# A change to a kernel

A Trainium2 kernel in Tile. Each change is traced through the code before it is run; then its result is given, and at the end why.

## The inputs

From the reference program:

~~~python
D_MODEL = 2048
BATCH = 1
SEQ = 512
DEPTH = 1
GRID_W = 64
MIX_WIDTH = D_MODEL
MLA_HEADS = 8
MLA_NOPE = 128
MLA_ROPE = 64
MLA_V = 128
MLA_Q_RANK = 512
MLA_KV_RANK = 256
ROPE_THETA = 10000.0
NA_HEADS = 8
NA_HEAD_DIM = 128
NA_ROWS_MAX = 8
NA_COLS = 16
D_FF = 4 * D_MODEL
Q_BLOCK = 128
NORM_EPS = 1e-6
MLA_WIDTH = MLA_HEADS * MLA_V
NA_WIDTH = NA_HEADS * NA_HEAD_DIM
MLA_QK = MLA_NOPE + MLA_ROPE
IN_COLS = MLA_Q_RANK + MLA_KV_RANK + MLA_ROPE + 3 * NA_WIDTH
kernel_name = "hybrid_mla_natten_sqrelu_block"
_drawn_inputs = setup_inputs
def setup_inputs(seed: int = 0) -> dict:
    key = jax.random.key(seed)
    ks = jax.random.split(key, 20)
    f32 = jnp.float32
    def nrm(k, shape, scale):
        return jax.random.normal(k, shape, f32) * scale
    def gain(k, n):
        return 1.0 + 0.02 * jax.random.normal(k, (DEPTH, n), f32)
    return {
        "x": jax.random.normal(ks[0], (BATCH, SEQ, D_MODEL), f32),
        "attn_norm_g": gain(ks[1], D_MODEL),
        "w_in": nrm(ks[2], (DEPTH, D_MODEL, IN_COLS), D_MODEL ** -0.5),
        "q_norm_g": gain(ks[3], MLA_Q_RANK),
        "w_uq": nrm(ks[4], (DEPTH, MLA_Q_RANK, MLA_HEADS * MLA_QK), MLA_Q_RANK ** -0.5),
        "kv_norm_g": gain(ks[5], MLA_KV_RANK),
        "w_ukv": nrm(ks[6], (DEPTH, MLA_KV_RANK, MLA_HEADS * (MLA_NOPE + MLA_V)), MLA_KV_RANK ** -0.5),
        "na_rpb": nrm(ks[7], (DEPTH, NA_HEADS, 2 * NA_ROWS_MAX - 1, 2 * NA_COLS - 1), 0.5),
        "mla_out_norm_g": gain(ks[8], MLA_WIDTH),
        "na_out_norm_g": gain(ks[9], NA_WIDTH),
        "w_out": nrm(ks[10], (DEPTH, MIX_WIDTH, D_MODEL), MIX_WIDTH ** -0.5),
        "mlp_norm_g": gain(ks[11], D_MODEL),
        "w_ff1": nrm(ks[12], (DEPTH, D_MODEL, D_FF), D_MODEL ** -0.5),
        "w_ff2": nrm(ks[13], (DEPTH, D_FF, D_MODEL), (1.5 * D_FF) ** -0.5),
        "final_norm_g": 1.0 + 0.02 * jax.random.normal(ks[14], (D_MODEL,), f32),
    }
def setup_inputs(seed=0):
    import zlib
    import numpy as np
    out = dict(_drawn_inputs(seed))
    spreads = {}
    factors = {'q_norm_g': 5.861,
     'kv_norm_g': 3.314,
     'mla_out_norm_g': 5.713,
     'na_out_norm_g': 5.424,
     'mlp_norm_g': 4.31,
     'final_norm_g': 2.8}
    for name, (base, spread) in spreads.items():
        noise = np.random.default_rng([zlib.crc32(name.encode()), seed]).standard_normal(out[name].shape)
        drawn = base * np.exp(spread * noise) if base else spread * noise
        out[name] = __import__('jax').numpy.asarray(drawn.astype(out[name].dtype))
    for name, factor in factors.items():
        out[name] = (out[name] * factor).astype(out[name].dtype)
    return out
~~~

## The kernel

This version passes the check below. Parts that the changes do not touch are left out, as marked.

~~~python
from contextlib import ExitStack
import numpy as np
import concourse.bass as bass
import concourse.tile as tile
from concourse import mybir
from concourse.masks import make_identity
from concourse._compat import with_exitstack
F32 = mybir.dt.float32
F32R = mybir.dt.float32r
AF = mybir.ActivationFunctionType
ALU = mybir.AluOpType
AX = mybir.AxisListType
PSUM = bass.MemoryType.PSUM
P = 128
D = 2048
S = 512
NM = S // P
DFF = 8192
QR, KVR, RP = 512, 256, 64
NCC = QR + KVR + RP
H = 8
# ... lines 22 to 24 left out
NA_SCALE = 128 ** -0.5
UNIT = 1024
CH = [512] + [1024] * 7 + [512]
NSP = 3
G_MLP, G_Q, G_KV, G_A, G_N, G_IN, G_END = 0, 16, 20, 22, 30, 38, 54
@with_exitstack
def block_kernel(ctx, tc, x, xT, w_c, w_ckv, w_qkv, w_uqn, w_uqr, w_ukv, rpb, gcols, w_out, w_ff1, w_ff2, w_ff2s, g_fin,
# ... lines 32 to 35 left out
    def open_pool(name, bufs=1, **kw):
        e = ExitStack()
        p = e.enter_context(tc.tile_pool(name=name, bufs=bufs, **kw))
        stacks[name] = e
        return p
    def close_pool(name):
        stacks.pop(name).close()
    const = open_pool("const", side="left")
    wp = open_pool("wp", side="left")
    ps_mm = open_pool("ps_mm", space=PSUM)
    ps_ax = open_pool("ps_ax", space=PSUM)
    def mmt(name):
        return ps_mm.tile([P, 512], F32, name=name, tag="mm", bufs=4)
    def sct(name):
        return ps_ax.tile([P, 512], F32, name=name, tag="sc", bufs=2)
    def trt(name):
        return ps_ax.tile([P, 512], F32, name=name, tag="tr", bufs=1)
    def pvt(name):
        return ps_ax.tile([P, 512], F32, name=name, tag="pv", bufs=1)
    def raw_unit(src, name):
        n = src.shape[-1]
        raw = wp.tile([P, UNIT], F32, name=name + "r", tag="raw", bufs=3)
        nc.sync.dma_start(out=raw[:, :n], in_=src)
        return raw[:, :n]
    def unit_bufs(name):
        return [wp.tile([P, UNIT], F32R, name=f"{name}{t}", tag=t, bufs=4) for t in ("hi", "lo")]
    def unit(src, k, name):
        raw = raw_unit(src, name)
        n = src.shape[-1]
        u = [t[:, :n] for t in unit_bufs(name)]
        split(u[0], u[1], raw)
        return [t.rearrange("p (k n) -> p k n", k=k) for t in u]
    def split(hi, lo, src, scale=None):
        if scale is None:
            nc.scalar.copy(hi, src)
            nc.vector.tensor_tensor(out=lo, in0=src, in1=hi.bitcast(F32), op=ALU.subtract)
        else:
            nc.scalar.activation(hi, src, AF.Copy, scale=scale)
            nc.vector.scalar_tensor_tensor(out=lo, in0=src, scalar=scale, in1=hi.bitcast(F32),
                                           op0=ALU.mult, op1=ALU.subtract)
    def mm3(ps, a, b, first, last):
        (ah, al), (bh, bl) = a, b
        nc.tensor.matmul(ps, ah, bh, start=first, stop=False)
        nc.tensor.matmul(ps, ah, bl, start=False, stop=False)
        nc.tensor.matmul(ps, al, bh, start=False, stop=last)
    def scaled_copy(i, dst, src, scale):
        if i % 2 == 0:
            nc.scalar.activation(dst, src, AF.Copy, scale=scale)
        else:
            nc.vector.tensor_scalar(out=dst, in0=src, scalar1=scale, scalar2=None, op0=ALU.mult)
    def pair(u, k, cs_):
        return tuple(t[:, k, cs_] for t in u)
    ident = const.tile([P, P], F32, name="ident")
    make_identity(nc, ident)
    nhalf = const.tile([P, 4], F32, name="nhalf")
    nc.gpsimd.memset(nhalf, -0.5)
    ones = const.tile([P, P], F32, name="ones")
    nc.gpsimd.memset(ones, 1.0)
    gc = const.tile([P, G_END], F32, name="gc")
    nc.scalar.dma_start(out=gc, in_=gcols)
    css = const.tile([P, 2, NM, RP // 2], F32, name="css")
    stat = const.tile([P, 96], F32, name="stat")
    def rstd(dst, ss, n, cnt):
        nc.vector.tensor_scalar(out=dst, in0=ss, scalar1=1.0 / n, scalar2=EPS, op0=ALU.mult, op1=ALU.add)
        nc.gpsimd.tensor_tensor(out=dst, in0=dst, in1=nhalf[:, :cnt], op=ALU.pow)
    HR = RP // 2
    KH = KD // 2
    SQ_, RQ_, SX, RX, SP, SS_ = 8, 12, 40, 4, 64, 68
    hpool = open_pool("hpool", side="right")
    AT = [[hpool.tile([P, 3, 256], F32R, name=f"AT{k}_{j}") for j in range(2)] for k in range(KH)]
    AS = [[hpool.tile([P, 4, 256], F32R, name=f"AS{k}_{j}") for j in range(2)] for k in range(KH)]
    lat = open_pool("lat", side="left")
    cn = lat.tile([P, NM, QR], F32, name="cn")
    ckn = lat.tile([P, NM, KVR + RP], F32, name="ckn")
# ... lines 110 to 140 stand in the diff
        TT(a12, a12, a11, ALU.subtract)
# ... lines 142 to 155 stand in the diff
        if pend is not None:
            sums(*pend)
# ... lines 158 to 171 stand in the diff
    sums(*pend)
    nc.scalar.dma_start(out=css, in_=cs)
# ... lines 174 to 188 stand in the diff
    g_d = tc.dram_tile([8, H, 47, 8], F32, name="g_d")
    b_d = tc.dram_tile([P, H, 256], F32, name="b_d")
    cq_d = tc.dram_tile([P, NM, QR], F32, name="cq_d")
    ckv_d = tc.dram_tile([P, NM, KVR], F32, name="ckv_d")
    kr_d = tc.dram_tile([P, NM, 2 * RP], F32, name="kr_d")
    q_d, k_d, v_d = ([tc.dram_tile([P, 1024], F32, name=f"{t}_d{p}") for p in range(4)] for t in "qkv")
    for qr in range(8):
        nc.gpsimd.dma_start(out=g_d[qr], in_=rpb[:, :, 7 - qr:15 - qr])
    for ql in range(16):
        nc.gpsimd.dma_start(out=b_d[ql * 8:(ql + 1) * 8],
                            in_=g_d[:, :, 15 - ql:47 - ql, :].rearrange("q h c r -> q h (c r)"))
    def opB(nm, src):
# ... lines 201 to 207 stand in the diff
                bh, bl = (t[:, kk] for t in bop)
                kw = dict(skip_group_check=True)
# ... lines 210 to 223 stand in the diff
        TT(v[0][:, :256], PY, m1, ALU.add)
        nc.scalar.copy(u2, PX)
        prod(PZ, "s1", opB(f"ot1{nm}", b11), True)
        nc.scalar.copy(z5, PZ)
        TT(b12, b22, b12, ALU.subtract)
        prod(PX, "s3", opB(f"ot3{nm}", b12), False)
        TT(v[1][:, 256:], PX, z5, ALU.add)
        prod(PZ, "s4", opB(f"ob22{nm}", b22), False)
        TT(v[1][:, :256], PZ, u2, ALU.add)
        TT(t2, b21, t2, ALU.subtract)
        prod(PX, "a22", opB(f"ot4{nm}", t2), False)
        return PX
# ... lines 236 to 242 stand in the diff
    def latents():
        for m in range(NM):
            nc.scalar.activation(jk, cn[:, m], AF.Square, accum_out=stat[:, SQ_ + m:SQ_ + m + 1])
        rstd(stat[:, RQ_:RQ_ + NM], stat[:, SQ_:SQ_ + NM], QR, NM)
        for m in range(NM):
            nc.scalar.activation(cn[:, m], cn[:, m], AF.Copy, scale=stat[:, RQ_ + m:RQ_ + m + 1])
        for m in range(NM):
            nc.scalar.activation(jk[:, :KVR], ckn[:, m, :KVR], AF.Square, accum_out=stat[:, 16 + m:17 + m])
        rstd(stat[:, 20:24], stat[:, 16:20], KVR, NM)
        for m in range(NM):
            c = ckn[:, m, :KVR]
            nc.scalar.activation(c, c, AF.Copy, scale=stat[:, 20 + m:21 + m])
        kt_ = jk.rearrange("p (j m r) -> p j m r", j=4, m=NM)
        x1, x2 = ckn[:, :, KVR:KVR + HR], ckn[:, :, KVR + HR:]
        for j, (a, f) in enumerate(((x1, css[:, 0]), (x2, css[:, 1]), (x1, css[:, 1]), (x2, css[:, 0]))):
            nc.vector.tensor_tensor(out=kt_[:, j], in0=a, in1=f, op=ALU.mult)
        nc.vector.tensor_tensor(out=krd[:, :, 0, :HR], in0=kt_[:, 0], in1=kt_[:, 1], op=ALU.subtract)
        nc.vector.tensor_tensor(out=krd[:, :, 0, HR:], in0=kt_[:, 2], in1=kt_[:, 3], op=ALU.add)
        nc.scalar.copy(krd[:, :, 1], krd[:, :, 0])
# ... lines 262 to 268 stand in the diff
        for nh in range(2):
            for kh in range(2):
                src = w_qkv[kh, 2 * i + nh]
                if nh == 0:
                    b.append(raw_unit(src, f"nb{kh}{nm}"))
                else:
                    t = nap.tile([P, UNIT], F32, name=f"nb{kh}1{nm}", tag="b1", bufs=2)
                    nc.sync.dma_start(out=t, in_=src)
                    b.append(t)
        def tile(t, w):
# ... lines 279 to 291 stand in the diff
            for g in range(2):
                t = sct(f"vt{p}_{g}").rearrange("p (m h d) -> p m h d", m=2, h=2)
                for mm in range(2):
                    m = 2 * g + mm
                    for h in range(2):
                        nc.tensor.transpose(t[:, mm, h], v[h][:, m * P:(m + 1) * P], ident)
                for mm in range(2):
                    m = 2 * g + mm
# ... lines 300 to 307 stand in the diff
    ssn = na.tile([P, S], F32, name="ssn")
    pbs = [na.tile([P, w], F32, name=f"pb{i}") for i, w in enumerate((256, 384, 384, 256))]
    nc.gpsimd.memset(pbs[0][:, 192:], 0.0)
    nc.gpsimd.memset(pbs[3][:, :64], 0.0)
    for i in (1, 2):
        nc.gpsimd.memset(pbs[i][:, :64], 0.0)
        nc.gpsimd.memset(pbs[i][:, 320:], 0.0)
    doff = (0, 64, 64, 64)
    k0s = (0, 64, 192, 320)
    nks = (192, 256, 256, 192)
    bvar = (0, 1, 1, 2)
# ... lines 319 to 325 stand in the diff
        nc.sync.dma_start(out=qT, in_=q_d[p][:, h2 * S:(h2 + 1) * S])
        nc.sync.dma_start(out=kT, in_=k_d[p][:, h2 * S:(h2 + 1) * S])
        nc.sync.dma_start(out=vn, in_=v_d[p].rearrange("p (m d) -> p m d", m=NM)[:, :, h2 * P:(h2 + 1) * P])
        bt = na.tile([P, 256], F32, name=f"bt{h}", tag="bt", bufs=1)
        nc.sync.dma_start(out=bt, in_=b_d[:, h, :])
# ... lines 331 to 360 stand in the diff
        nc.scalar.activation(og, po, AF.Copy, scale=gc[:, goff + h:goff + h + 1])
        if h == 0:
            nc.scalar.activation(ss, po, AF.Square)
        else:
            nc.scalar.activation(sq, po, AF.Square)
            nc.gpsimd.tensor_tensor(out=ss, in0=ss, in1=sq, op=ALU.add)
        nc.scalar.dma_start(out=dst[h * P:(h + 1) * P, :], in_=og)
    def token_rstd(ss, col, name):
        t = trt(name)
        for m in range(NM):
            nc.tensor.matmul(t[:, m:m + 1], ss[:, m * P:(m + 1) * P], ones[:, :1], start=True, stop=True)
# ... lines 372 to 385 stand in the diff
    qst = [qsp.tile([P, S], F32R, name=f"qst{h}") for h in range(H)]
    krh = qsp.tile([P, S], F32R, name="krh")
# ... lines 388 to 454 stand in the diff
        uq = unit(w_uqn[0, p], 4, f"wq{p}")
        return uq, unit(w_ukv[0, p], 2, f"wk{p}")
    def mla_qk(h, uq, u):
        h2 = h % 2
        pq = mmt(f"mq{h}")
        for k in range(4):
            mm3(pq, pair(uq, k, slice(h2 * P, (h2 + 1) * P)), tuple(c[:, k] for c in cq), k == 0, k == 3)
        qq = [att.tile([P, S], F32R, name=f"mqs{h}_{j}", tag=f"mq{j}", bufs=2) for j in range(2)]
        split(qq[0], qq[1], pq)
        pk = mmt(f"mk{h}")
        for k in range(2):
            mm3(pk, pair(u, k, slice(h2 * 256, h2 * 256 + 128)), tuple(c[:, k] for c in ckv), k == 0, k == 1)
        kk = [att.tile([P, S], F32R, name=f"mks{h}_{j}", tag=f"mk{j}", bufs=2) for j in range(2)]
        split(kk[0], kk[1], pk)
        return qq, kk
    def mla_v(p, u):
        v = [att.tile([P, NM, 256], F32R, name=f"mv{p}_{j}", tag=f"mv{j}", bufs=2) for j in range(2)]
        for m in range(NM):
            pv_ = mmt(f"mvp{p}_{m}")
            for k in range(2):
                mm3(pv_[:, :256].rearrange("p (h c) -> p h c", h=2), tuple(c[:, k, m * P:(m + 1) * P] for c in ckv),
                    tuple(t[:, k].rearrange("p (h c) -> p h c", h=2)[:, :, 128:] for t in u), k == 0, k == 1)
            split(v[0][:, m], v[1][:, m], pv_[:, :256])
        return v
    def mla_attn(p, h2, q, k, v):
        h = 2 * p + h2
        po = pvt(f"mo{h}")
        for half in range(2):
            pT = [att.tile([P, NM, 256], F32R, name=f"mpt{h}_{half}_{j}", tag=f"mpt{j}", bufs=2) for j in range(2)]
            for qh in range(2):
                i = 2 * half + qh
                isl = slice(i * P, (i + 1) * P)
                sp = sct(f"ms{h}_{i}")
                mm3(sp, tuple(t[:, isl] for t in q), k, True, False)
                nc.tensor.matmul(sp, qst[h][:, isl], krh, start=False, stop=False)
                nc.tensor.matmul(sp, qst[h][:RP, isl], krl, start=False, stop=True)
                st = att.tile([P, 4], F32, name=f"mst{h}_{i}", tag="mst", bufs=6)
                nc.vector.reduce_max(out=st[:, 0:1], in_=sp, axis=AX.X)
                nc.vector.tensor_scalar(out=st[:, 1:2], in0=st[:, 0:1], scalar1=-MLA_SCALE, scalar2=None, op0=ALU.mult)
                pb = att.tile([P, S], F32, name=f"mp{h}_{i}", tag="mp", bufs=3)
                nc.scalar.activation(pb, sp, AF.Exp, bias=st[:, 1:2], scale=MLA_SCALE, accum_out=st[:, 2:3])
                nc.vector.reciprocal(out=st[:, 3:4], in_=st[:, 2:3])
                nc.vector.tensor_scalar(out=pb, in0=pb, scalar1=st[:, 3:4], scalar2=None, op0=ALU.mult)
                t = trt(f"mt{h}_{i}")
                for b in range(NM):
                    nc.tensor.transpose(t[:, b * P:(b + 1) * P], pb[:, b * P:(b + 1) * P], ident)
                tv = t.rearrange("p (k n) -> p k n", k=NM)
                split(pT[0][:, :, qh * P:(qh + 1) * P], pT[1][:, :, qh * P:(qh + 1) * P], tv)
# ... lines 503 to 509 stand in the diff
        if h % 2 == 0:
            wts[p] = mla_weights(p)
        qks[h] = mla_qk(h, *wts[p])
# ... lines 513 to 520 stand in the diff
    def iot(name):
        return [iop.tile([P, UNIT], F32R, name=f"{name}_{j}", tag=f"io{j}", bufs=4) for j in range(2)]
    def load_T(src, i, name):
        t = [v.rearrange("p (k n) -> p k n", k=2) for v in iot(f"{name}{i}")]
        raw = wp.tile([P, UNIT], F32, name=f"{name}{i}r", tag="raw", bufs=3)
        rv = raw.rearrange("p (k n) -> p k n", k=2)
        nc.sync.dma_start(out=rv, in_=src.rearrange("(h p) n -> p h n", p=P)[:, 2 * i:2 * i + 2, :])
        split(t[0], t[1], rv)
        return t
    def out_half(aT, koff, n, evac, after=None, before=None):
        ps = [mmt(f"wo{koff}_{n}_{m}") for m in range(NM)]
        for g in range(4):
            u = unit(w_out[koff // 2 + g, n], 2, f"wo{koff}_{n}_{g}")
            for j in range(2):
                k = 2 * g + j
                for m in range(NM):
                    mm3(ps[m], tuple(t[:, j, m * P:(m + 1) * P] for t in aT[g]), pair(u, j, slice(0, 512)), k == 0, k == H - 1)
            if after is not None:
                after(g)
        if before is not None:
            before()
        for m in range(NM):
            evac(m, ps[m])
    aT = []
    X = []
    nT = [load_T(n_d, i, "nT") for i in range(4)]
    def load_X(n):
        for m in range(NM):
            nc.sync.dma_start(out=X[n][m], in_=x[m * P:(m + 1) * P, n * 512:(n + 1) * 512])
    def swap_pools():
        token_rstd(ssa, RA, "ra")
        close_pool("att")
        close_pool("qsp")
        xpool = open_pool("xpool", side="left")
        X.extend([xpool.tile([P, 512], F32, name=f"X{n}_{m}") for m in range(NM)] for n in range(4))
        load_X(0)
    for n in range(4):
        if n > 0:
            load_X(n)
        def ev(m, ps, n=n):
            xs = X[n][m]
            nc.vector.scalar_tensor_tensor(out=xs, in0=ps, scalar=stat[:, RN + m:RN + m + 1], in1=xs, op0=ALU.mult, op1=ALU.add)
        out_half(nT, 8, n, ev, (lambda g: aT.append(load_T(a_d, g, "aT"))) if n == 3 else None, swap_pools if n == 0 else None)
    ops1 = open_pool("ops1", side="right")
    hrp = open_pool("hrp", side="right")
    hr = hrp.tile([P, 8, S], F32, name="hr")
    hs_ = [hrp.tile([P, S], F32, name=f"hs{m}") for m in range(NM)]
    x_d = [tc.dram_tile([S, 512], F32, name=f"x_d{n}") for n in range(4)]
    ssx = const.tile([P, NM, 4], F32, name="ssx")
    ST = 48
    A = {k: [None, None] for k in ("a11", "a12", "a22", "s1", "s2", "s3", "s4")}
    def opt(pool, nm, g):
        if pool is iop:
            A[nm][g] = [v.rearrange("p (k n) -> p k n", k=4) for v in iot(f"{nm}_{g}")]
        else:
            A[nm][g] = [pool.tile([P, 4, 256], F32R, name=f"{nm}_{g}_{j}") for j in range(2)]
        return A[nm][g]
    def mix(n, t, pools, pool4):
        g = n % 2
        gks = [gc[:, G_MLP + 4 * n + j:G_MLP + 4 * n + j + 1] for j in range(4)]
# ... lines 581 to 608 left out
        def rest(pool):
# ... lines 610 to 613 left out
    for n in range(4):
        def ev(m, ps, n=n):
# ... lines 616 to 641 left out
        rest = mix(n, t, *((ops1, ops1) if n < 3 else (iop, rk)))
# ... lines 643 to 650 left out
    R2 = 32
    es = stat[:, ST + 8:ST + 8 + NM]
    nc.vector.reciprocal(out=es, in_=stat[:, ST:ST + NM])
# ... lines 654 to 656 left out
    nc.vector.reciprocal(out=stat[:, R2:R2 + NM], in_=stat[:, R2:R2 + NM])
# ... lines 658 to 673 left out
    def getA(a, kk):
        return tuple(t[:, kk % 4] for t in A[a][kk // 4])
    def ff1_pair(i):
# ... lines 677 to 679 left out
        t2 = sb(rk, "t2", i, UNIT, 1) if i else wp.tile([P, UNIT], F32, name="t2_0", tag="raw", bufs=3)
        PX = strassen_t(f"_{i}", getA, b, sb(rk, "m1", i, 256, 1), lambda t, w: sb(rk, t, i, w, 1), v, t2)
# ... lines 682 to 687 left out
        if strassen(c):
            a11, a21, a12, a22 = (vt[:, j * 256:(j + 1) * 256] for j in range(4))
            st = sb(vp, "sv", i, UNIT, 2)
            s1, s2, s3, s4 = (st[:, j * 256:(j + 1) * 256] for j in range(4))
# ... lines 692 to 707 left out
    F, SS = {}, {}
# ... lines 709 to 726 left out
        raw = fsp.tile([P, UNIT], F32, name=f"sr{c}_{q}", tag="fr", bufs=2)
# ... lines 728 to 731 left out
    def fk(c, k, m):
        nk = CH[c] // 256
# ... lines 734 to 742 left out
    def plain(c, n, k0, hook):
        ps = [f2t(f"f2_{c}_{n}_{m}") for m in range(NM)]
# ... lines 745 to 758 left out
    def sprod(ps, c, a, b, first):
        kw = dict(skip_group_check=True)
        src = (F if a[0] == "a" else SS)[c]
        for mm in range(2):
# ... lines 763 to 771 left out
    def spair(c, j, hook):
        nm = f"{c}_{j}"
        kg = 2 * (c - 1)
        def ld(kh, nh):
            src = w_ff2s[kg + kh, 2 * j + nh]
# ... lines 777 to 786 left out
        PX, PY, PZ = (half(f2t(f"s{x}{nm}")) for x in "xyz")
        t2 = fsp.tile([P, UNIT], F32, name=f"st2_{nm}", tag="st2", bufs=1)
# ... lines 789 to 811 left out
    k0 = 0
    for q in range(2):
        load_f(0, q)
    for c in range(NC_ - 1):
        nf = [(load_f, c + 1, q) for q in range(CH[c + 1] // 256)]
        ns_ = [(load_s, c + 1, q) for q in range(4)] if strassen(c + 1) else []
        def pop(lst):
            if lst:
                f, *a = lst.pop(0)
                f(*a)
# ... lines 822 to 838 left out
    for n in range(4):
        for g in range(2):
            src = w_ff2[k0 // 256 + g, n]
# ... lines 842 to 854 left out
    RF = 36
# ... lines 856 to 866 left out
    for m in range(NM):
        jk = lpool.tile([P, S], F32, name=f"fj{m}", tag="fj", bufs=1)
# ... lines 869 to 871 left out
        for n in range(4):
            ps = f2t(f"f2l_{m}_{n}")
            for k in range(4):
                mm3(ps, fk(NC_ - 1, k, m), pair(us[n, k // 2], k % 2, slice(0, 512)), k == 0, k == 3)
            xs = xf[n]
            nc.vector.scalar_tensor_tensor(out=xs, in0=ps, scalar=stat[:, R2 + m:R2 + m + 1], in1=xs, op0=ALU.mult, op1=ALU.add)
            nc.scalar.activation(jk, xs, AF.Square, accum_out=ssx[:, m, n:n + 1])
            if n < 3:
                TT(xs, xs, gF[:, n * 512:(n + 1) * 512], ALU.mult)
        r = stat[:, RF + m:RF + m + 1]
        nc.vector.reduce_sum(out=r, in_=ssx[:, m], axis=AX.X)
        rstd(r, r, D, 1)
        for n in (0, 3, 1, 2):
            sl = slice(n * 512, (n + 1) * 512)
            xs = xf[n]
            if n == 3:
                nc.vector.scalar_tensor_tensor(out=xs, in0=xs, scalar=r, in1=gF[:, sl], op0=ALU.mult, op1=ALU.mult)
# ... lines 889 to 891 left out
    for name in ("lpool", "fpool", "iop", "sfp", "ps_ax", "ps_mm", "wp", "const"):
        close_pool(name)
def _constants():
    t = np.arange(S)
    pos = ((t % 8) * 64 + t // 8).astype(np.float32)
    half = RP // 2
    inv = (np.float32(10000.0) ** (-np.arange(half, dtype=np.float32) / np.float32(half))).astype(np.float32)
    ang = (pos[:, None] * inv[None, :]).astype(np.float32)
    cs = np.stack([np.cos(ang), np.sin(ang)]).astype(np.float32)
    cs = np.ascontiguousarray(cs.reshape(2, NM, P, half).transpose(2, 0, 1, 3))
    mask = np.zeros((P, 3, 256), np.float32)
    ql = np.arange(P)[:, None] // 8
    j = np.arange(256)[None, :] // 8
    for v, (col, kcol) in enumerate(((ql, j - 8), (16 + ql, 8 + j), (48 + ql, 40 + j))):
        st = np.clip(col - 8, 0, 48)
        ok = (kcol >= st) & (kcol < st + 16)
        mask[:, v] = np.where(ok, 0.0, -1e30)
    return cs, mask
def kernel(**inputs):
    import concourse.bacc as bacc
    from concourse.bass_utils import run_bass_kernel_spmd
    a = {k: np.asarray(v) for k, v in inputs.items()}
# ... lines 914 to 916 left out
    rp = np.zeros((H, 47, 15), np.float32)
    rp[:, 8:39, :] = rpb.transpose(0, 2, 1)
    cs, mask = _constants()
    xp = a["x"].reshape(8, 64, D).transpose(1, 0, 2).reshape(S, D)
    gcols = np.concatenate([cols(a[n][0]) for n in ("mlp_norm_g", "q_norm_g", "kv_norm_g", "mla_out_norm_g", "na_out_norm_g", "attn_norm_g")], axis=1)
    def pack(w, k, n):
        kk, nn = w.shape
        return w.reshape(kk // (k * P), k, P, nn // n, n).transpose(0, 3, 2, 1, 4).reshape(kk // (k * P), nn // n, P, k * n)
    w2, r0 = [], 0
    for ch in CH:
        w2.append(a["w_ff2"][0][r0:r0 + ch].reshape(ch // 256, 2, P, D).transpose(1, 0, 2, 3).reshape(ch, D))
        r0 += ch
    w2 = np.concatenate(w2)
# ... lines 930 to 936 stand in the diff
        "w_uqn": pack(w_uq[:, :, :P].reshape(QR, H * P), 4, 256), "w_uqr": pack(w_uq[:, :, P:].reshape(QR, H * RP), 2, 512),
        "w_ukv": pack(a["w_ukv"][0], 2, 512),
        "rpb": rp, "gcols": gcols, "w_out": pack(a["w_out"][0], 2, 512), "w_ff1": pack(a["w_ff1"][0], 8, P),
        "w_ff2": pack(w2, 2, 512), "w_ff2s": pack(w2[512:DFF - 512, :NSP * 512], 4, 256), "g_fin": a["final_norm_g"], "cs": cs, "mask": mask,
    }
    nc = bacc.Bacc("TRN2", target_bir_lowering=False, num_devices=1)
    arrays, args = {}, []
    for name, v in feeds.items():
        v = np.ascontiguousarray(v)
        arrays[f"in_{name}_dram"] = v
        args.append(nc.dram_tensor(f"in_{name}_dram", v.shape, mybir.dt.from_np(v.dtype), kind="ExternalInput").ap())
    args.append(nc.dram_tensor("out_0_dram", (S, D), F32, kind="ExternalOutput").ap())
    with tile.TileContext(nc) as tc:
# ... lines 950 to 952 left out
    return np.ascontiguousarray(y.reshape(64, 8, D).transpose(1, 0, 2)).reshape(1, S, D)
~~~

## The check

Each version is built for the chip and then run in the instruction-level simulator with its race detector on. The run must end, and the outputs must be finite and agree with the reference within bounds. A version can fail by a data race, a semaphore race, a deadlock, NaN or inf, wrong values, a read of memory that it has not written, or a refusal by the build. The simulator fills memory that was never written with NaN and refuses most reads of bytes that still belong to an earlier tile. Tile gives a tile its slot at its first write; tiles of one tag take their slots in the order in which the code first writes them, while other ready work may be reordered; a deadlock over slots is found when the kernel is built. The race detector takes semaphore waits and drains, with what follows from them, as order. Queue order serves between TensorE's matmuls and transposes, except in the row-tile case below; on another engine it does not order a compute instruction's write after an earlier compute instruction's read, whatever the distance. It also counts as data races, when nothing orders them, two engines on one PSUM bank and 32-partition quadrant, reads included; two matmuls from different row tiles of one tiling mode into one bank and quadrant; and two Pool instructions in which different Q7 cores both read or both write the same 16 partitions, the cores being counted from each operand's start partition. A wait on an engine's compute instruction covers its earlier compute instructions. Most reads of SBUF or PSUM bytes last written under another tensor's name are refused, padding included.

## Change 1, to the kernel above

~~~diff
--- before.py
+++ after.py
@@ -110,31 +110,33 @@
     krd = lat.tile([P, NM, 2, RP], F32, name="krd")
     jk = lat.tile([P, QR], F32, name="jk")
     ln = open_pool("ln", side="left")
-    def square_sum(i, dst, src, junk):
-        nc.scalar.activation(junk, src, AF.Square, accum_out=dst)
-    def spread(name, col, ps):
-        for m in range(NM):
-            dg = ln.tile([P, P], F32, name=f"{name}{m}", tag="dg", bufs=2)
-            nc.vector.tensor_scalar(out=dg, in0=ident, scalar1=stat[:, col + m:col + m + 1], scalar2=None, op0=ALU.mult)
-            nc.tensor.matmul(ps[:, m * P:(m + 1) * P], ones, dg, start=True, stop=True)
-    xv = x.rearrange("(m p) n -> p m n", p=P)
-    xc = ln.tile([P, NM, 256], F32, name="xc", tag="xn", bufs=1)
-    nc.sync.dma_start(out=xc, in_=xv[:, :, :256])
-    rB = ln.tile([P, 4, 256], F32, name="rB")
+    rB = ln.tile([P, S], F32, name="rB")
+    SO = (2, 3, 0, 1)
+    def load_xT(k):
+        t = ln.tile([P, 4, 256], F32, name=f"xt{k}", tag="xt", bufs=4)
+        for j in range(2 if k == 0 else 1):
+            w = 2 if k == 0 else 4
+            nc.sync.dma_start(out=t[:, j * w:(j + 1) * w], in_=xT[k].rearrange("p (b n) -> p b n", b=4)[:, j * w:(j + 1) * w])
+        return t
+    xt0 = load_xT(0)
+    ab = ln.tile([P, S], F32, name="ab")
+    x0 = xt0[:, :2].rearrange("p b n -> p (b n)")
+    nc.vector.scalar_tensor_tensor(out=ab, in0=x0, scalar=-1.0, in1=x0, op0=ALU.mult, op1=ALU.max)
+    rt_ = mmt("rbt")
+    nc.tensor.matmul(rt_, ones, ab, start=True, stop=True)
+    nc.vector.tensor_scalar(out=ab, in0=rt_, scalar1=1.0 / P, scalar2=1e-3, op0=ALU.mult, op1=ALU.add)
+    nc.vector.reciprocal(out=rB, in_=ab)
+    rB3 = rB.rearrange("p (b n) -> p b n", b=2)
+    rc = mmt("rc")
     for m in range(NM):
-        square_sum(m, stat[:, SP + m:SP + m + 1], xc[:, m], xc[:, m])
-    rstd(stat[:, SS_:SS_ + NM], stat[:, SP:SP + NM], 256, NM)
-    rt_ = mmt("rbt")
-    spread("dg", SS_, rt_)
-    rt2 = rt_.rearrange("p (h n) -> p h n", h=2)
-    nc.vector.tensor_copy(out=rB[:, 1:3], in_=rt2[:, 0:1].broadcast_to([P, 2, 256]))
-    nc.vector.tensor_copy(out=rB[:, 0:4:3], in_=rt2[:, 1:2].broadcast_to([P, 2, 256]))
+        nc.tensor.matmul(rc[:, m:m + 1], rB[:, SO[m] * P:(SO[m] + 1) * P], ident[:, :1], start=True, stop=True)
+    nc.vector.reciprocal(out=stat[:, SS_:SS_ + NM], in_=rc[:, :NM])
     pcs = [mmt(f"pc{m}") for m in range(NM)]
     pks = [(sct, sct, trt, pvt)[m](f"pk{m}")[:, :KVR + RP] for m in range(NM)]
     def TT(out, a, b, op):
         nc.vector.tensor_tensor(out=out, in0=a, in1=b, op=op)
     def sums(k, xt):
-        a21, a11, a12, a22 = (xt[:, b] for b in range(4))
+        a21, a11, a22, a12 = (xt[:, b] for b in range(4))
         TT(a22, a21, a22, ALU.add)
         TT(a21, a11, a21, ALU.subtract)
         TT(a11, a22, a11, ALU.subtract)
@@ -142,14 +144,13 @@
         split(AS[k][0], AS[k][1], xt)
     pend = None
     for k in range(KH):
-        xt = ln.tile([P, 4, 256], F32, name=f"xt{k}", tag="xt", bufs=4)
-        nc.sync.dma_start(out=xt, in_=xT[k].rearrange("p (b n) -> p b n", b=4))
+        xt = load_xT(k) if k else xt0
         u = unit(w_c[k, 0], 2, f"wc{k}")
         u2 = unit(w_ckv[k, 0], 2, f"wk{k}")
         for j in range(2):
             nc.vector.scalar_tensor_tensor(out=xt[:, 2 * j:2 * j + 2], in0=xt[:, 2 * j:2 * j + 2],
                                            scalar=gc[:, G_IN + k + KH * j:G_IN + k + KH * j + 1],
-                                           in1=rB[:, 2 * j:2 * j + 2], op0=ALU.mult, op1=ALU.mult)
+                                           in1=rB3, op0=ALU.mult, op1=ALU.mult)
         a21 = [ln.tile([P, 256], F32R, name=f"a21_{k}_{j}", tag=f"a21{j}", bufs=2) for j in range(2)]
         split(AT[k][0], AT[k][1], xt[:, 1:4])
         split(a21[0], a21[1], xt[:, 0])
@@ -158,14 +159,14 @@
         pend = (k, xt)
         xn = ln.tile([P, 1024], F32, name=f"xn{k}", tag="xn", bufs=1)
         nc.sync.dma_start(out=xn, in_=x[(k // 2) * P:(k // 2 + 1) * P, (k % 2) * 1024:(k % 2 + 1) * 1024])
-        square_sum(k, stat[:, SX + k:SX + k + 1], xn, xn)
+        nc.scalar.activation(xn, xn, AF.Square, accum_out=stat[:, SX + k:SX + k + 1])
         for j in range(2):
             for m in range(NM):
                 ms = slice(m % 2 * P, (m % 2 + 1) * P)
                 if j == 0 and m > 1:
                     a = tuple(t[:, ms] for t in a21)
                 else:
-                    a = tuple(t[:, (m // 2 + 1 if j else 0), ms] for t in AT[k])
+                    a = tuple(t[:, (2 - m // 2 if j else 0), ms] for t in AT[k])
                 st, sp_ = k == 0 and j == 0, k == KH - 1 and j == 1
                 mm3(pcs[m], a, pair(u, j, slice(0, QR)), st, sp_)
                 mm3(pks[m], a, pair(u2, j, slice(0, KVR + RP)), st, sp_)
@@ -174,15 +175,17 @@
     nc.vector.reduce_sum(out=stat[:, RX:RX + NM], in_=stat[:, SX:SX + 2 * NM].rearrange("p (m j) -> p m j", j=2), axis=AX.X)
     r_ = stat[:, RX:RX + NM]
     nc.vector.tensor_scalar(out=r_, in0=r_, scalar1=1.0 / D, scalar2=EPS, op0=ALU.mult, op1=ALU.add)
+    nc.gpsimd.tensor_tensor(out=r_, in0=r_, in1=nhalf[:, :NM], op=ALU.pow)
     TT(r_, r_, stat[:, SS_:SS_ + NM], ALU.mult)
-    TT(r_, r_, stat[:, SS_:SS_ + NM], ALU.mult)
-    nc.gpsimd.tensor_tensor(out=r_, in0=r_, in1=nhalf[:, :NM], op=ALU.pow)
     for m in range(NM):
         scaled_copy(m, cn[:, m], pcs[m], stat[:, RX + m:RX + m + 1])
     for m in range(NM):
         scaled_copy(m + 1, ckn[:, m], pks[m], stat[:, RX + m:RX + m + 1])
     rt_ = mmt("rhot")
-    spread("dh", RX, rt_)
+    for m in range(NM):
+        dg = ln.tile([P, P], F32, name=f"dg{m}", tag="dg", bufs=2)
+        nc.vector.tensor_scalar(out=dg, in0=ident, scalar1=stat[:, RX + m:RX + m + 1], scalar2=None, op0=ALU.mult)
+        nc.tensor.matmul(rt_[:, m * P:(m + 1) * P], ones, dg, start=True, stop=True)
     close_pool("ln")
     n_d = tc.dram_tile([P * H, S], F32, name="n_d")
     a_d = tc.dram_tile([P * H, S], F32, name="a_d")
@@ -201,7 +204,15 @@
         u = unit_bufs(nm)
         split(u[0], u[1], src)
         return [t.rearrange("p (k n) -> p k n", k=8) for t in u]
-    def strassen_t(nm, getA, b, m1, tile, v, t2, mid=None):
+    now, tasks = [0], []
+    def hook():
+        now[0] += 1
+        while tasks and tasks[0][0] <= now[0]:
+            tasks.pop(0)[2]()
+    def at(due, fn):
+        tasks.append((due, len(tasks), fn))
+        tasks.sort(key=lambda t: t[:2])
+    def strassen_t(nm, getA, b, m1, tile, v, t2):
         def prod(ps, a, bop, first):
             for kk in range(8):
                 ah, al = getA(a, kk)
@@ -210,14 +221,13 @@
                 nc.tensor.matmul(ps, bh, ah, start=first and kk == 0, stop=False, **kw)
                 nc.tensor.matmul(ps, bh, al, start=False, stop=False, **kw)
                 nc.tensor.matmul(ps, bl, ah, start=False, stop=kk == 7, **kw)
+            hook()
         b11, b21, b12, b22 = b
         PX, PY, PZ = mmt(f"px{nm}")[:, :256], mmt(f"py{nm}")[:, :256], mmt(f"pz{nm}")[:, :256]
         prod(PX, "a11", opB(f"ob11{nm}", b11), True)
         u2, z5 = tile("u2", 256), tile("z5", 256)
         nc.scalar.copy(m1, PX)
         prod(PY, "a12", opB(f"ob21{nm}", b21), True)
-        if mid is not None:
-            mid()
         TT(b11, b12, b11, ALU.subtract)
         TT(t2, b22, b11, ALU.subtract)
         prod(PX, "s2", opB(f"ot2{nm}", t2), False)
@@ -236,7 +246,7 @@
     nap = open_pool("nap", side="right")
     rho = nap.tile([P, S], F32, name="rho")
     nc.vector.tensor_copy(out=rho, in_=rt_)
-    HA = {"a11": (0, AT), "a12": (1, AT), "a22": (2, AT), "s3": (0, AS), "s2": (1, AS), "s4": (2, AS), "s1": (3, AS)}
+    HA = {"a11": (0, AT), "a12": (2, AT), "a22": (1, AT), "s3": (0, AS), "s2": (1, AS), "s4": (3, AS), "s1": (2, AS)}
     def getH(a, kk):
         b, t = HA[a]
         return tuple(w[:, b] for w in t[kk])
@@ -262,7 +272,7 @@
         nc.sync.dma_start(out=cq_d, in_=cn)
         nc.sync.dma_start(out=ckv_d, in_=ckn[:, :, :KVR])
         nc.sync.dma_start(out=kr_d, in_=krd.rearrange("p m d r -> p m (d r)"))
-    def na_proj(which, p, mid):
+    def na_proj(which, p):
         i = which * 4 + p
         nm = f"_{which}{p}"
         b = []
@@ -279,13 +289,13 @@
             return nap.tile([P, w], F32, name=f"n{t}{nm}", tag=t, bufs=1)
         vt = nap.tile([P, 1024], F32, name=f"nv{nm}", tag="v", bufs=2)
         v = [vt[:, h * 512:(h + 1) * 512] for h in range(2)]
-        PX = strassen_t(nm, getH, b, tile("m1", 256), tile, v, tile("t2", UNIT), mid)
+        PX = strassen_t(nm, getH, b, tile("m1", 256), tile, v, tile("t2", UNIT))
         if which < 2:
             nc.scalar.copy(v[0][:, 256:], PX)
             vv = vt.rearrange("p (h n) -> p h n", h=2)
             TT(vv, vv, rho.unsqueeze(1).broadcast_to([P, 2, S]), ALU.mult)
             nc.scalar.dma_start(out=(q_d, k_d)[which][p], in_=vt)
-            return None
+            return
         nc.scalar.copy(v[0][:, 256:], PX)
         def rest():
             vn = nap.tile([P, NM, 256], F32, name=f"vn{p}", tag="v", bufs=2)
@@ -300,8 +310,8 @@
                     nc.scalar.activation(vn[:, m].rearrange("p (h d) -> p h d", h=2), t[:, mm], AF.Copy,
                                          scale=stat[:, RX + m:RX + m + 1])
             nc.scalar.dma_start(out=v_d[p], in_=vn.rearrange("p m d -> p (m d)"))
-        return rest
-    vT = [na_proj(2, 0, None)]
+        at(now[0] + 2, rest)
+    na_proj(2, 0)
     latents()
     close_pool("lat")
     na = open_pool("na", side="left")
@@ -319,7 +329,7 @@
     boff = (64, 0, 0, 0)
     blk0 = (0, 0, 1, 2)
     nblk = (2, 3, 3, 2)
-    def na_attn(h):
+    def na_load(h):
         p, h2 = h // 2, h % 2
         qT, kT = (na.tile([P, S], F32, name=f"n{t}{h}", tag=f"n{t}", bufs=1) for t in "qk")
         vn = na.tile([P, NM, P], F32, name=f"nvn{h}", tag="nv", bufs=1)
@@ -331,30 +341,46 @@
         bm = na.tile([P, 3, 256], F32, name=f"bm{h}", tag="bm", bufs=1)
         nc.sync.dma_start(out=bm, in_=mask)
         nc.gpsimd.tensor_tensor(out=bm, in0=bm, in1=bt.unsqueeze(1).broadcast_to([P, 3, 256]), op=ALU.add)
-        po = pvt(f"no{h}")
+        return h, qT, kT, vn, bm
+    def na_steps(h, t0, gap):
+        d = {}
+        def start():
+            d["in"] = na_load(h)
+        at(t0 - 3, start)
         for i in range(4):
-            nk, k0 = nks[i], k0s[i]
-            sp = sct(f"ns{h}_{i}")
-            nc.tensor.matmul(sp[:, :nk], qT[:, i * P:(i + 1) * P], kT[:, k0:k0 + nk], start=True, stop=True)
-            pb = pbs[i]
-            pd = pb[:, doff[i]:doff[i] + nk]
-            nc.vector.scalar_tensor_tensor(out=pd, in0=sp[:, :nk], scalar=NA_SCALE,
-                                           in1=bm[:, bvar[i], boff[i]:boff[i] + nk], op0=ALU.mult, op1=ALU.add)
-            st = na.tile([P, 3], F32, name=f"nst{h}_{i}", tag="nst", bufs=4)
-            nc.vector.tensor_reduce(out=st[:, 0:1], in_=pd, axis=AX.X, op=ALU.max, negate=True)
-            nc.scalar.activation(pd, pd, AF.Exp, bias=st[:, 0:1], scale=1.0, accum_out=st[:, 1:2])
-            nc.vector.reciprocal(out=st[:, 2:3], in_=st[:, 1:2])
-            nc.vector.tensor_scalar(out=pd, in0=pd, scalar1=st[:, 2:3], scalar2=None, op0=ALU.mult)
-            tp = trt(f"nt{h}_{i}")
-            nb = nblk[i]
-            for b in range(nb):
-                nc.tensor.transpose(tp[:, b * P:(b + 1) * P], pb[:, b * P:(b + 1) * P], ident)
-            pT = na.tile([P, 384], F32, name=f"npt{h}_{i}", tag="npt", bufs=2)
-            nc.scalar.copy(pT[:, :nb * P], tp[:, :nb * P])
-            for b in range(nb):
-                nc.tensor.matmul(po[:, i * P:(i + 1) * P], vn[:, blk0[i] + b],
-                                 pT[:, b * P:(b + 1) * P], start=(b == 0), stop=(b == nb - 1))
-        finish_head(na, po, h, G_N, ssn, n_d, "n", 1)
+            t = t0 + int(i * gap)
+            def s1(i=i):
+                _, qT, kT, vn, bm = d["in"]
+                nk, k0 = nks[i], k0s[i]
+                sp = sct(f"ns{h}_{i}")
+                nc.tensor.matmul(sp[:, :nk], qT[:, i * P:(i + 1) * P], kT[:, k0:k0 + nk], start=True, stop=True)
+                pd = pbs[i][:, doff[i]:doff[i] + nk]
+                nc.vector.scalar_tensor_tensor(out=pd, in0=sp[:, :nk], scalar=NA_SCALE,
+                                               in1=bm[:, bvar[i], boff[i]:boff[i] + nk], op0=ALU.mult, op1=ALU.add)
+                st = na.tile([P, 3], F32, name=f"nst{h}_{i}", tag="nst", bufs=4)
+                nc.vector.tensor_reduce(out=st[:, 0:1], in_=pd, axis=AX.X, op=ALU.max, negate=True)
+                nc.scalar.activation(pd, pd, AF.Exp, bias=st[:, 0:1], scale=1.0, accum_out=st[:, 1:2])
+                nc.vector.reciprocal(out=st[:, 2:3], in_=st[:, 1:2])
+                nc.vector.tensor_scalar(out=pd, in0=pd, scalar1=st[:, 2:3], scalar2=None, op0=ALU.mult)
+            def s2(i=i):
+                tp = trt(f"nt{h}_{i}")
+                nb = nblk[i]
+                for b in range(nb):
+                    nc.tensor.transpose(tp[:, b * P:(b + 1) * P], pbs[i][:, b * P:(b + 1) * P], ident)
+                d[i] = na.tile([P, 384], F32, name=f"npt{h}_{i}", tag="npt", bufs=2)
+                nc.scalar.copy(d[i][:, :nb * P], tp[:, :nb * P])
+            def s3(i=i):
+                if i == 0:
+                    d["po"] = pvt(f"no{h}")
+                po, nb, vn = d["po"], nblk[i], d["in"][3]
+                for b in range(nb):
+                    nc.tensor.matmul(po[:, i * P:(i + 1) * P], vn[:, blk0[i] + b],
+                                     d[i][:, b * P:(b + 1) * P], start=(b == 0), stop=(b == nb - 1))
+                if i == 3:
+                    finish_head(na, po, h, G_N, ssn, n_d, "n", 1)
+            at(t, s1)
+            at(t + 2, s2)
+            at(t + 3, s3)
     def finish_head(pool, po, h, goff, ss, dst, tag, bufs=2):
         sq = pool.tile([P, S], F32, name=f"{tag}sq{h}", tag="fsq", bufs=1)
         og = pool.tile([P, S], F32, name=f"{tag}og{h}", tag="fog", bufs=bufs)
@@ -372,14 +398,12 @@
         nc.vector.tensor_scalar(out=stat[:, col:col + NM], in0=t[:, :NM], scalar1=1.0 / (H * P), scalar2=EPS, op0=ALU.mult, op1=ALU.add)
         nc.gpsimd.tensor_tensor(out=stat[:, col:col + NM], in0=stat[:, col:col + NM], in1=nhalf[:, :NM], op=ALU.pow)
     RN, RA, R2, RF = 24, 28, 32, 36
-    mid = vT[0]
     for p in range(4):
         for which in (2, 0, 1):
             if (p, which) != (0, 2):
-                mid = na_proj(which, p, mid)
-        if p > 0:
-            for h2 in range(2):
-                na_attn(2 * p - 2 + h2)
+                na_proj(which, p)
+        for h2 in range(2):
+            na_steps(2 * p + h2, now[0] + 4 + 8 * h2, 2)
     close_pool("nap")
     close_pool("hpool")
     qsp = open_pool("qsp", side="right")
@@ -388,67 +412,63 @@
     krl = qsp.tile([RP, S], F32R, name="krl")
     cq = [qsp.tile([P, 4, S], F32R, name=f"cq{j}") for j in range(2)]
     ckv = [qsp.tile([P, 2, S], F32R, name=f"ckv{j}") for j in range(2)]
-    ln = open_pool("ln", side="right")
+    ln = open_pool("ln", side="left")
     cn = ln.tile([P, NM, QR], F32, name="cnl")
     ckn = ln.tile([P, NM, KVR], F32, name="cknl")
     krs = ln.tile([P, NM, 2 * RP], F32, name="krs")
     nc.sync.dma_start(out=cn, in_=cq_d)
     nc.sync.dma_start(out=ckn, in_=ckv_d)
     nc.sync.dma_start(out=krs, in_=kr_d)
+    hook()
+    hook()
     for k in range(4):
-        t = (trt, pvt)[k % 2](f"ct{k}")
+        t = sct(f"ct{k}")
         for m in range(NM):
             nc.tensor.transpose(t[:, m * P:(m + 1) * P], cn[:, m, k * P:(k + 1) * P], ident)
         split(cq[0][:, k], cq[1][:, k], t, gc[:, G_Q + k:G_Q + k + 1])
+    hook()
+    for k in range(2):
+        t = sct(f"kt{k}")
+        for m in range(NM):
+            nc.tensor.transpose(t[:, m * P:(m + 1) * P], ckn[:, m, k * P:(k + 1) * P], ident)
+        split(ckv[0][:, k], ckv[1][:, k], t, gc[:, G_KV + k:G_KV + k + 1])
+    hook()
+    t = sct("krt")
+    for m in range(NM):
+        nc.tensor.transpose(t[:, m * P:(m + 1) * P], krs[:, m], ident)
+    nc.scalar.copy(krh, t)
+    nc.vector.tensor_tensor(out=krl, in0=t[:RP], in1=krh[:RP].bitcast(F32), op=ALU.subtract)
     urs = []
     for g in range(2):
         raw = raw_unit(w_uqr[g, 0], f"wr{g}")
         hi, lo = unit_bufs(f"wr{g}")
         split(hi, lo, raw)
         urs.append((hi, lo))
-    pr = []
+    qrn = ln.tile([P, NM, H, 2, 2, HR], F32, name="qrn")
     for m in range(NM):
-        pt = (mmt, sct)[m % 2](f"pr{m}")
+        pt = mmt(f"pr{m}")
         for k in range(4):
             mm3(pt, tuple(c[:, k, m * P:(m + 1) * P] for c in cq),
                 tuple(t[:, (k % 2) * 512:(k % 2 + 1) * 512] for t in urs[k // 2]), k == 0, k == 3)
-        pr.append(pt)
-    for k in range(2):
-        t = (trt, pvt)[k](f"kt{k}")
-        for m in range(NM):
-            nc.tensor.transpose(t[:, m * P:(m + 1) * P], ckn[:, m, k * P:(k + 1) * P], ident)
-        split(ckv[0][:, k], ckv[1][:, k], t, gc[:, G_KV + k:G_KV + k + 1])
-    t = trt("krt")
-    for m in range(NM):
-        nc.tensor.transpose(t[:, m * P:(m + 1) * P], krs[:, m], ident)
-    nc.scalar.copy(krh, t)
-    nc.vector.tensor_tensor(out=krl, in0=t[:RP], in1=krh[:RP].bitcast(F32), op=ALU.subtract)
-    qrn = ln.tile([P, NM, H, 2, 2, HR], F32, name="qrn")
-    for m in range(NM):
-        pv_ = pr[m].rearrange("p (h d r) -> p h d r", h=H, d=2)
+        hook()
+        pv_ = pt.rearrange("p (h d r) -> p h d r", h=H, d=2)
         cb = css[:, 0, m].unsqueeze(1).broadcast_to([P, H, HR])
         sb_ = css[:, 1, m].unsqueeze(1).broadcast_to([P, H, HR])
-        tt = [ln.tile([P, H, HR], F32, name=f"rt{m}_{j}", tag=f"rt{j}", bufs=1) for j in range(4)]
-        for j, (d, f) in enumerate(((0, cb), (1, sb_), (0, sb_), (1, cb))):
-            nc.vector.tensor_tensor(out=tt[j], in0=pv_[:, :, d], in1=f, op=ALU.mult)
-        nc.vector.tensor_tensor(out=qrn[:, m, :, 0, 0], in0=tt[0], in1=tt[1], op=ALU.subtract)
-        nc.vector.tensor_tensor(out=qrn[:, m, :, 0, 1], in0=tt[2], in1=tt[3], op=ALU.add)
+        for d, (f0, f1, op) in enumerate(((cb, sb_, ALU.subtract), (sb_, cb, ALU.add))):
+            o = qrn[:, m, :, 0, d]
+            tmp = ln.tile([P, H, HR], F32, name=f"rt{m}_{d}", tag="rt", bufs=2)
+            nc.vector.tensor_tensor(out=o, in0=pv_[:, :, 0], in1=f0, op=ALU.mult)
+            nc.vector.tensor_tensor(out=tmp, in0=pv_[:, :, 1], in1=f1, op=ALU.mult)
+            nc.vector.tensor_tensor(out=o, in0=o, in1=tmp, op=op)
         nc.scalar.copy(qrn[:, m, :, 1], qrn[:, m, :, 0])
-    def rope_T():
-        for h in range(H):
-            t = (pvt, trt)[h % 2](f"qt{h}")
-            for m in range(NM):
-                nc.tensor.transpose(t[:, m * P:(m + 1) * P],
-                                    qrn[:, m, h].rearrange("p e d r -> p (e d r)"), ident)
-            nc.scalar.copy(qst[h], t)
-            lo = qst[h][RP:]
-            nc.vector.tensor_tensor(out=lo, in0=t[RP:], in1=lo.bitcast(F32), op=ALU.subtract)
-    na_attn(6)
-    rope_T()
-    close_pool("ln")
-    na_attn(7)
-    token_rstd(ssn, RN, "rn")
-    close_pool("na")
+    def rope_T(h):
+        t = sct(f"qt{h}")
+        for m in range(NM):
+            nc.tensor.transpose(t[:, m * P:(m + 1) * P], qrn[:, m, h].rearrange("p e d r -> p (e d r)"), ident)
+        nc.scalar.copy(qst[h], t)
+        lo = qst[h][RP:]
+        nc.vector.tensor_tensor(out=lo, in0=t[RP:], in1=lo.bitcast(F32), op=ALU.subtract)
+    RN, RA, R2, RF = 24, 28, 32, 36
     att = open_pool("att", side="right")
     ssa = att.tile([P, S], F32, name="ssa")
     def mla_weights(p):
@@ -503,7 +523,7 @@
             for b in range(NM):
                 mm3(po[:, half * 256:(half + 1) * 256], tuple(t[:, b, h2 * P:(h2 + 1) * P] for t in v),
                     tuple(t[:, b] for t in pT), b == 0, b == NM - 1)
-        finish_head(att, po, h, G_A, ssa, a_d, "a")
+        finish_head(att, po, h, G_A, ssa, a_d, "a", 1)
     wts, vs, qks = {}, {}, {}
     def mla_proj(h):
         p = h // 2
@@ -513,8 +533,19 @@
         if h % 2 == 0:
             vs[p] = mla_v(p, wts[p][1])
     mla_proj(0)
+    hook()
+    mla_proj(1)
+    hook()
     for h in range(H):
-        if h + 1 < H:
+        rope_T(h)
+        hook()
+    close_pool("ln")
+    while tasks:
+        hook()
+    token_rstd(ssn, RN, "rn")
+    close_pool("na")
+    for h in range(H):
+        if 0 < h < H - 1:
             mla_proj(h + 1)
         mla_attn(h // 2, h % 2, *qks[h], vs[h // 2])
     iop = open_pool("iop", side="left")
@@ -930,7 +961,7 @@
     w_in, w_uq = a["w_in"][0], a["w_uq"][0].reshape(QR, H, QK)
     kperm = np.arange(D).reshape(2, D // 256, P).transpose(1, 0, 2).reshape(-1)
     xh = xp.T.reshape(2, D // 256, P, S)
-    xh = np.concatenate([xh[0][:, :, S // 2:], xh[0][:, :, :S // 2], xh[1]], axis=2)
+    xh = np.concatenate([xh[0][:, :, S // 2:], xh[0][:, :, :S // 2], xh[1][:, :, S // 2:], xh[1][:, :, :S // 2]], axis=2)
     feeds = {
         "x": xp, "xT": xh,
         "w_c": pack(w_in[kperm, :QR], 2, QR), "w_ckv": pack(w_in[kperm, QR:NCC], 2, KVR + RP), "w_qkv": pack(w_in[:, NCC:], 8, P),
~~~

### Trace

1. Hunks in order.
 - Norm prologue: `xc`, `square_sum`, `spread` go. `rB` becomes [P,512]; new `load_xT`, `xt0`, `ab`, `rc` (tag mm), `SO`.
 - `sums` renames blocks 2 and 3.
 - k loop: `xt0` reused, `in1=rB3`, `AT` index `2 - m // 2`.
 - Stat: pow moved before a single `TT`; `spread` inlined.
 - `hook`/`at` queue added; `strassen_t` loses `mid`; `HA` re-indexed.
 - `na_proj` queues `rest`; `na_attn` becomes `na_load` plus `na_steps`.
 - Tail: `ln` moves to the left, transposes use `sct`, rope uses one temp, `rope_T(h)` is per head, and `att` opens while `na` and `ln` are open.
 - `finish_head(att...)` gets bufs 1; the projection loop shifts; the host `xh` order changes.

2. Is the block order consistent? The host concatenates xh[0] late tokens, xh[0] early, xh[1] late, xh[1] early. With a11 = early tokens of half 0, the blocks are a21, a11, a22, a12, as `a21, a11, a22, a12 = ...` says. `AT` takes `xt[:, 1:4]`: 0 a11, 1 a22, 2 a12. `HA` has a12 at 2 and a22 at 1. In the latent matmul with j=1, m=0,1 gives index 2 (a12, early) and m=2,3 gives 1 (a22, late). j=0 keeps a11 and a21. All agree.

3. `sums`: block 2 becomes a21+a22 = s1; block 0 a11-a21 = s3; block 1 s1-a11 = s2; `TT(a12, a12, a11, ...)` puts a12-s2 = s4 in block 3. `HA`: s3 0, s2 1, s1 2, s4 3. Correct.

4. Does the token scale cancel? `ab` = max(-x, x) over 128 features, and the ones matmul gives each partition the same column sum. `rB` = 1/(mean+1e-3), columns late then early, so `rB3` suits blocks 0,1 and 2,3 alike. `rc[:, m]` picks rB[0, token]; token block 0 lies at columns 256-383, which is SO[0]=2, and block 2 at columns 0-127, which is SO[2]=0. `stat` SS_ holds 1/rB. RX is (mean+eps)^-0.5 times 1/rB, so `cn` and `rho` undo rB. The old double `TT` served a pow taken after it, so a single product is right.

5. New operands: the x0 read precedes the in-place scaling in code, and the tile dependency orders them. `ab` is rewritten from PSUM only after the matmul that produced `rt_` has read it. `rc` uses four start=True matmuls in one bank on different columns; the PSUM page of the Trainium skill says such a start clears bits and not data, and none of these accumulates. Tag mm: rbt, rc, pc0, pc1 fill four slots; pc2 and pc3 wait for rbt and rc, whose readers need nothing from pcs. Both halves of `xt0` are loaded (blocks 0:2, then 2:4).

6. Hook counts: each `strassen_t` has seven prods, so seven hooks. The first projection reaches now=7, with rest0 due 9. p=0 ends at 21. Head 0 has t0=25, load at 22; head 1 has t0=33, load at 30. p=1 covers 22 to 42, with rest1 due 30. Head 1's last step is 33+9=42, inside p=1. p=3 ends at 84, exactly head 5's last step (75+9). So no task that needs `nap` survives `close_pool("nap")`.

7. Does each load follow its DRAM writes? For head 2 (p=1), the v_d write is at 30, q_d after 35, k_d after 42, and the load at 43. Head 0: v_d at 9, k_d after 21, load at 22. Closed. Tag "v" with two slots: `rest` runs at the next projection's second prod, before its first `v` write after the third prod. The order is nv, vn, nv, as before.

8. Suspicion: head h+1 loads at t0+5 into single-buffer tags, yet head h's fourth `s1` reads qT, kT and bm at t0+6, and `s3` reads vn until t0+9. Can this overwrite or deadlock? The new tile gets its slot at its first write, only after the old tile's release, which depends on all its accessors; overwriting is excluded. For a cycle, head h's late steps would have to need head h+1.
 - ns{h}_3 takes sc at t0+6, before ns{h+1}_0 at t0+8.
 - nt{h}_3 is at t0+8, before nt{h+1}_0 at t0+10.
 - no{h} ends at t0+9, before no{h+1} starts at t0+11.
 - pbs[0] is rewritten at t0+8, after its transpose at t0+2.
 - npt, nst, fsq and fog follow head order.
 No edge runs backward. The early load is only delayed, because other ready work may be scheduled ahead of it. A scheduler that held strict code order would stall here; the stated reordering argues against that.

9. PSUM in the mixed stream: tasks use sc, tr and pv; prods use mm. `no{h}` holds pv from t+3 to t+9, and the tail's former pv users (ct, kt, qt) now take sc. A hook between prods on PX cannot clear its bits, since it touches other banks.

10. Tail: hooks 85 and 86, 87 after ct, 88 after kt, 89-92 in the pr loop, 93 after `mla_proj(0)`, 94 after `mla_proj(1)`, 95-102 with `rope_T`. Head 6 runs 88-97; head 7 loads at 93 and runs 96-105. `while tasks` drains 103-105 before `token_rstd(ssn...)` and `close_pool("na")`. Left side closes ln, then na: stack order. `qst` is complete before the first `mla_attn`.

11. Rope: d=0 gives x1·cos − x2·sin, d=1 x1·sin + x2·cos, each using `o` in place; it matches the removed lines. Each operation has one PSUM input at most.

12. Space with na, ln, qsp and att open, in bytes per partition.
 - const about 2752; wp 12288+32768 = 45056.
 - na 2048+5120+4096+2048+1024+3072+128+3072+4096 = 24704.
 - ln 8192+4096+2048+16384+2048 = 32768.
 - qsp 16384+4096+16384+8192 = 45056.
 - att 2048+16384+16384+16384+192+6144+4096 = 61632.
 The sum is 211968. The SBUF page gives about 208 KiB, 212992. The passing code's earlier peak supports that limit: const, wp, na, hpool 114688 and nap 25600 make 212800. It fits, by about 1 KiB.

13. Projection order: 0 and 1 first, then h=1..6 project 2..7; each head is projected once. mq and mk with two buffers hold heads 0 and 1; head 2 reuses head 0's slot after `mla_attn(0)`. Single `fog` in att just waits for its store.

14. `ff1_pair` passes seven positional arguments, matching the new signature, and `hook` then finds `tasks` empty. Whether left-out lines rebind `hook` is not visible.

15. Weighing: no fault was found. The riskiest new access is the load at t0+5 into bufs=1 tags still to be read; it is closed by release on all accessors and by the forward-only order of the steps. The second risk is the tight space, closed by 211968 being under the earlier peak. The forecast is a pass.

Verdict before the run: it passes the check (chance of passing: 80 in 100).

### Result

The version passed the check.

## Why change 1 passed

A near version deadlocked:

~~~text
DeadlockException: Deadlock detected!
Tile nb1_00r_1126 (needed by I-1127, InstDMACopy from kernel.py::58) is waiting for a slot of tag 'raw' of pool 'wp' (bufs=3); all of that tag's slots are held by nb0_00r_1124, nb0_20r_856, nb1_20r_858.
Tile rc_777 (needed by I-778, InstMatmult from kernel.py::177) is waiting for a slot of tag 'mm' of pool 'ps_mm' (bufs=4); all of that tag's slots are held by pc0_135, pc1_136, pc2_137, pc3_138.
If the tiles on a line above must be live at the same time, raise bufs= for their tag or give some of them another tag.
  line 980, in kernel: with tile.TileContext(nc) as tc:
~~~

From that version to this one:

~~~diff
--- before.py
+++ after.py
@@ -128,4 +128,8 @@
     nc.vector.reciprocal(out=rB, in_=ab)
     rB3 = rB.rearrange("p (b n) -> p b n", b=2)
+    rc = mmt("rc")
+    for m in range(NM):
+        nc.tensor.matmul(rc[:, m:m + 1], rB[:, SO[m] * P:(SO[m] + 1) * P], ident[:, :1], start=True, stop=True)
+    nc.vector.reciprocal(out=stat[:, SS_:SS_ + NM], in_=rc[:, :NM])
     pcs = [mmt(f"pc{m}") for m in range(NM)]
     pks = [(sct, sct, trt, pvt)[m](f"pk{m}")[:, :KVR + RP] for m in range(NM)]
@@ -173,8 +177,4 @@
     nc.vector.tensor_scalar(out=r_, in0=r_, scalar1=1.0 / D, scalar2=EPS, op0=ALU.mult, op1=ALU.add)
     nc.gpsimd.tensor_tensor(out=r_, in0=r_, in1=nhalf[:, :NM], op=ALU.pow)
-    rc = mmt("rc")
-    for m in range(NM):
-        nc.tensor.matmul(rc[:, m:m + 1], rB[:, SO[m] * P:(SO[m] + 1) * P], ident[:, :1], start=True, stop=True)
-    nc.vector.reciprocal(out=stat[:, SS_:SS_ + NM], in_=rc[:, :NM])
     TT(r_, r_, stat[:, SS_:SS_ + NM], ALU.mult)
     for m in range(NM):
~~~

The change most easily breaks in the four-slot tag `mm`. `rc` is allocated and read before `pcs = [mmt(f"pc{m}") for m in range(NM)]`. Its matmuls need only `rB` and `ident`, and its one reader writes `stat[:, SS_:SS_ + NM]`. The slots go to rbt, rc, pc0 and pc1. pc2 and pc3 take the first two again, since neither rbt's reader nor rc's needs a pc tile.

The near version has the same lines after the accumulation. By then pc0 to pc3 hold every `mm` slot until `scaled_copy(m, cn[:, m], pcs[m], ...)` reads them. That copy needs RX, `TT(r_, r_, stat[:, SS_:SS_ + NM], ALU.mult)` needs SS_, and SS_ needs rc. The cycle is closed. The message names it: rc_777 waits for tag 'mm', held by pc0_135, pc1_136, pc2_137 and pc3_138. The line on tag 'raw' is likely a consequence.

The deciding rule comes from the check's text and this message: a tile takes its slot at its first write, in code order within a tag, and waits until a slot is freed. The near version yields no program.

On a chip. No chip run of this version is shown, and a pass in the simulator leaves that open.

The trace in hindsight. The forecast was right. Step 5 decided it: "pc2 and pc3 wait for rbt and rc, whose readers need nothing from pcs" is the order that the near version breaks. Step 15 ranked the early loads first instead.

None of the steps fails. Recounted: seven hooks per projection, head 5 ending at 84, head 7 at 105, and 211968 bytes against about 208 KiB.

Step 8 said that a scheduler in strict code order would stall on the load at t0+5 and relied on the stated reordering; step 12 left a margin of about 1 KiB. The pass shows that this build neither stalls there nor runs out of space. Step 14 rested on left-out lines for a rebinding of `hook`.

To carry over. When a change adds a PSUM tile to a full tag, check whether the tiles holding that tag's slots can be released without the new tile's result. If their evacuation needs it, its first write must come before they fill the tag, or, as the message says, it needs a larger `bufs=` or another tag.
